# A change to a kernel

A Trainium2 kernel in Tile for eight cores. Each change is traced through the code before it is run; then its result is given, and at the end why.

## The inputs

From the reference program:

~~~python
D_MODEL = 1024
BATCH = 1
SEQ = 1024
DEPTH = 1
GRID_W = 64
CTX_LEN = 256
HEAD_DIM = 64
ATTN_HEADS = 8
ATTN_KV_HEADS = 2
GQA_GROUP = ATTN_HEADS // ATTN_KV_HEADS
RET_HEADS = 8
ATTN_WIDTH = ATTN_HEADS * HEAD_DIM
KV_WIDTH = ATTN_KV_HEADS * HEAD_DIM
RET_WIDTH = RET_HEADS * HEAD_DIM
MIX_WIDTH = ATTN_WIDTH + RET_WIDTH
IN_PROJ_WIDTH = ATTN_WIDTH + 2 * KV_WIDTH + 4 * RET_WIDTH
SPLITS = (ATTN_WIDTH, ATTN_WIDTH + KV_WIDTH, ATTN_WIDTH + 2 * KV_WIDTH,
          ATTN_WIDTH + 2 * KV_WIDTH + RET_WIDTH, ATTN_WIDTH + 2 * KV_WIDTH + 2 * RET_WIDTH,
          ATTN_WIDTH + 2 * KV_WIDTH + 3 * RET_WIDTH)
FFN_HIDDEN = -(-8 * D_MODEL // (3 * 256)) * 256
N_MOD = 6
QBLOCK = 128
RET_CHUNK = 128
ROPE_BASE = 10000.0
ATTN_SCALE = HEAD_DIM ** -0.5
EPS = 1e-6
kernel_name = 'hybrid_gqa_retention_dit_block'
_drawn_inputs = setup_float32
def setup_float32(seed: int = 0) -> dict:
    key = jax.random.key(0)
    ks = jax.random.split(key, 18)
    D = D_MODEL
    nrm = lambda k, shape: jax.random.normal(k, shape, jnp.float32)
    w = lambda k, shape, fan_in, g=1.0: nrm(k, shape) * (g * fan_in ** -0.5)
    gain = lambda k, shape: 1.0 + 0.05 * nrm(k, shape)
    gammas = 1.0 - 2.0 ** (-5.0 - jnp.arange(RET_HEADS, dtype=jnp.float32))
    base = jnp.log(-jnp.log(gammas))
    return {
        'x': nrm(ks[0], (BATCH, SEQ, D)),
        'c': nrm(ks[1], (BATCH, D)),
        'ctx': nrm(ks[2], (BATCH, CTX_LEN, D)),
        'c_ctx': nrm(ks[3], (D,)),
        'w_mod': w(ks[4], (DEPTH, D, N_MOD * D), D, 0.5),
        'b_mod': 0.02 * nrm(ks[5], (DEPTH, N_MOD * D)),
        'g_pre_mix': gain(ks[6], (DEPTH, D)),
        'g_post_mix': gain(ks[7], (DEPTH, D)),
        'g_pre_ffn': gain(ks[8], (DEPTH, D)),
        'g_post_ffn': gain(ks[9], (DEPTH, D)),
        'w_in': w(ks[10], (DEPTH, D, IN_PROJ_WIDTH), D),
        'q_norm_g': gain(ks[11], (DEPTH, HEAD_DIM)),
        'k_norm_g': gain(ks[12], (DEPTH, HEAD_DIM)),
        'ret_decay_fwd': base + 0.1 * nrm(ks[13], (DEPTH, RET_HEADS)),
        'ret_decay_bwd': base + 0.1 * nrm(ks[14], (DEPTH, RET_HEADS)),
        'w_out': w(ks[15], (DEPTH, MIX_WIDTH, D), MIX_WIDTH),
        'w_ffn_in': w(ks[16], (DEPTH, D, 2 * FFN_HIDDEN), D),
        'w_ffn_out': w(ks[17], (DEPTH, FFN_HIDDEN, D), FFN_HIDDEN),
    }
def setup_float32(seed=0):
    import zlib
    import numpy as np
    out = dict(_drawn_inputs(seed))
    spreads = {}
    factors = {'g_post_mix': 3.746,
     'g_pre_ffn': 2.991,
     'g_post_ffn': 3.8,
     'q_norm_g': 8.0,
     'k_norm_g': 8.0}
    for name, (base, spread) in spreads.items():
        noise = np.random.default_rng([zlib.crc32(name.encode()), seed]).standard_normal(out[name].shape)
        drawn = base * np.exp(spread * noise) if base else spread * noise
        out[name] = __import__('jax').numpy.asarray(drawn.astype(out[name].dtype))
    for name, factor in factors.items():
        out[name] = (out[name] * factor).astype(out[name].dtype)
    return out
def setup_inputs():
    return {k: jnp.asarray(v).astype(jnp.bfloat16) for k, v in setup_float32(0).items()}
~~~

## The kernel

This version passes the check below.

~~~python
import numpy as np
import concourse.bass as bass
from concourse import mybir
BF = mybir.dt.bfloat16
H16 = mybir.dt.float16
F32 = mybir.dt.float32
ACT = mybir.ActivationFunctionType
OP = mybir.AluOpType
AX = mybir.AxisListType
ET = mybir.EngineType
EPS = 1e-6
D = 1024
HID = 2816
ALL = [list(range(8))]
DEPTH = 3
WBUFS = 17
def input_shard_spec():
    eight = ("core_a", "core_b", "hbm")
    return {
        "x": (None, eight, None),
        "c": (None, eight),
        "c_ctx": (eight,),
        "w_mod": (None, eight, None),
    }
def _tables():
    import ml_dtypes
    n_freq = 16
    inv = 10000.0 ** (-np.arange(n_freq, dtype=np.float64) / n_freq)
    pos = np.arange(1024)
    ang = np.concatenate([(pos // 64)[:, None] * inv, (pos % 64)[:, None] * inv], axis=1)
    c, s = np.cos(ang), np.sin(ang)
    rope = np.concatenate([c, c, -s, s], axis=1).astype(np.float32)
    p = np.arange(128, dtype=np.float32)
    j, i = np.meshgrid(p, p, indexing="ij")
    posrow = np.concatenate([np.tile(p + 1, (64, 1)), np.tile(128 - p, (64, 1))], axis=0)
    posc = -np.stack([127 - p, p, 255 - p, 127 - p, p, 128 + p, p, p], axis=1)
    tab = np.concatenate([np.eye(128), np.maximum(i - j, 0), np.maximum(j - i, 0), posrow, posc], axis=1)
    return rope, tab.astype(ml_dtypes.bfloat16)
def kernel(tc, ins, outs):
    nc = tc.nc
    V, S, G, T = nc.vector, nc.scalar, nc.gpsimd, nc.tensor
    out = outs[0]
    rope_np, tab_np = _tables()
    rope_d = nc.inline_tensor(rope_np, name="rope_tab")
    tab_d = nc.inline_tensor(tab_np, name="const_tab")
    with (
        tc.sbuf_pool(name="cst", bufs=1) as cp,
        tc.sbuf_pool(name="wts", bufs=WBUFS) as wp,
        tc.sbuf_pool(name="wrk", bufs=2) as kp,
        tc.psum_pool(name="ps", bufs=8) as pp,
    ):
        n = [0]
        def sb(shape, dt, name, tag=None):
            return cp.tile(shape, dt, name=name, tag=tag or name)
        def tmp(shape, dt, tag, bufs=2):
            n[0] += 1
            return kp.tile(shape, dt, name=f"{tag}_{n[0]}", tag=tag, bufs=bufs)
        def psB(shape=(128, 512), dt=F32, hint="psB"):
            n[0] += 1
            return pp.tile(list(shape), dt, name=f"{hint}{n[0]}", tag="B", bufs=8)
        modr = sb([128, 8, 32], F32, "modr")
        modr2 = sb([128, 8, 32], F32, "modr2")
        KX = sb([65, 8, 256], H16, "KX")
        VX = sb([128, 8, 130], BF, "VX")
        KVr = sb([128, 8, 64], BF, "KVr")
        STr = sb([128, 8, 64], BF, "STr")
        OUTr = [sb([128, 8, 256], BF, f"OUTr{i}") for i in range(4)]
        with (
            tc.collective(
                replica_groups=ALL,
                shared_outs=[modr[:], modr2[:], KX[0:64], VX[:], KVr[:], STr[:]] + [o[:] for o in OUTr],
                sems=10,
            ) as cc,
            tc.manual_schedule(engines={ET.PE, ET.Activation, ET.DVE, ET.Pool, ET.SP}),
        ):
            sems = list(cc.sems)
            def bcast(dst, src, repeat=None, rearrange=None):
                s = sems.pop(0)
                kw = dict(repeat=repeat) if repeat else dict(rearrange=rearrange)
                inc = cc.remote_dma_broadcast_einops(dst, src, remote_sem=s, **kw)
                cc.wait_inc(s, inc, acquire=[dst])
            issued = []
            def dep(d, on, why):
                tc.add_manual_dep(d.ins, on.ins.name, mybir.DependencyInfo(mybir.DependencyClass.Sync, mybir.DependencyReason.DATA), reason=why)
            def wload(dst, src, after=None):
                d = nc.sync.dma_start(out=dst, in_=src)
                if len(issued) >= DEPTH:
                    dep(d, issued[-DEPTH], "pace the weight stream")
                if after is not None:
                    dep(d, after, "behind an exchange")
                issued.append(d)
            def wtile():
                n[0] += 1
                return wp.tile([128, 2048], BF, name=f"w{n[0]}", tag="w")
            def wpiece(src, after=None):
                t = wtile()
                wload(t[:].rearrange("p (k n) -> p k n", k=src.shape[1]) if len(src.shape) == 3 else t[:], src, after)
                return t
            def wblock(src, c0, after=None):
                return [wpiece(src[:, 4 * h:4 * h + 4, c0:c0 + 512], after if h == 0 else None) for h in range(2)]
            wmod = ins["w_mod"][0]
            win = ins["w_in"][0].rearrange("(k p) n -> p k n", p=128)
            wo = ins["w_out"][0].rearrange("(k p) n -> p k n", p=128)
            ccol = sb([128, 2], BF, "ccol")
            nc.sync.dma_start(out=ccol[:, 0:1], in_=ins["c"][:, :].rearrange("o p -> p o"))
            S.dma_start(out=ccol[:, 1:2], in_=ins["c_ctx"][:].unsqueeze(1))
            wm1 = wpiece(wmod[:, 0:2048])
            xt = sb([128, D], BF, "xt")
            nc.sync.dma_start(out=xt[:], in_=ins["x"][0])
            vecs = sb([80, 128], BF, "vecs")
            nc.sync.dma_start(out=vecs[0:48, :], in_=ins["b_mod"][0].rearrange("(r q) -> r q", q=128))
            for i, g in enumerate(("g_pre_mix", "g_post_mix", "g_pre_ffn", "g_post_ffn")):
                nc.sync.dma_start(out=vecs[48 + 8 * i:56 + 8 * i, :], in_=ins[g][0].rearrange("(r q) -> r q", q=128))
            S.preload_act_table_set("natural_log_exp_and_others")
            tab = sb([128, 520], BF, "tab")
            S.dma_start(out=tab[:], in_=tab_d[:, :])
            dec = sb([128, 18], BF, "dec")
            S.dma_start(out=dec[:, 0:8], in_=ins["ret_decay_fwd"][0].partition_broadcast(128))
            S.dma_start(out=dec[:, 8:16], in_=ins["ret_decay_bwd"][0].partition_broadcast(128))
            gqk = sb([128, 128], BF, "gqk")
            pid = nc.gpsimd.partition_id()
            ropet = sb([128, 128], F32, "ropet")
            G.dma_start(out=ropet[:], in_=rope_d[bass.ds(pid * 128, 128), :])
            G.dma_start(out=dec[:, 16:17], in_=ins["ret_decay_fwd"][0, bass.ds(pid, 1)].partition_broadcast(128))
            G.dma_start(out=dec[:, 17:18], in_=ins["ret_decay_bwd"][0, bass.ds(pid, 1)].partition_broadcast(128))
            KC = sb([65, 2, 256], H16, "KC")
            vpay = sb([128, 2, 65], BF, "vpay")
            VC = sb([128, 2, 2, 65], BF, "VC")
            V.memset(KX[64:65], 1.0)
            V.memset(KC[64:65], 1.0)
            V.memset(vpay[:, :, 64:65], 1.0)
            V.memset(VC[:, :, :, 64:65], 1.0)
            epst = sb([128, 1], F32, "epst")
            V.memset(epst[:], EPS)
            onet = sb([128, 1], F32, "onet")
            V.memset(onet[:], 1.0)
            ln8 = sb([128, 1], F32, "ln8")
            V.memset(ln8[:], float(np.log(0.125)))
            ident = tab[:, 0:128]
            identh = sb([128, 128], H16, "identh")
            def warm(ps, count):
                w = ps.shape[-1] if len(ps.shape) == 2 else None
                for _ in range(count):
                    T.matmul(ps[:, 0:512], ident, tab[:, 0:512], start=True, stop=True, skip_group_check=True)
            def rstd(ss, width):
                r = tmp([128, width], F32, f"rstd{width}", bufs=4)
                m = tmp([128, width], F32, f"ms{width}", bufs=4)
                S.activation(m[:], ss, ACT.Ln, bias=epst[:])
                S.activation(r[:], m[:], ACT.Exp, scale=-0.5)
                return r
            def sumsq(src, s):
                junk = tmp([128, D], BF, "junk", bufs=1)
                S.activation(junk[:, 0:src.shape[-1]], src, ACT.Square, scale=1.0 / 32, accum_out=s)
            csil = sb([128, 2], BF, "csil")
            ce = sb([128, 2], F32, "ce")
            S.activation(ce[:], ccol[:], ACT.Exp, scale=-1.0)
            V.tensor_scalar(ce[:], ce[:], 1.0, None, OP.add)
            V.reciprocal(ce[:], ce[:])
            V.tensor_tensor(csil[:], ce[:], ccol[:], OP.mult)
            V.tensor_copy(identh[:], ident)
            psm = psB([128, 16, 2])
            for b in range(16):
                T.matmul(psm[:, b, :], wm1[:, b * 128:(b + 1) * 128], csil[:], start=(b == 0), stop=True, skip_group_check=True)
            mod1 = sb([128, 32], F32, "mod1")
            gate = V.tensor_copy(mod1[:], psm[:].rearrange("p a b -> p (a b)"))
            bcast(modr[:], mod1[:], repeat="R p f -> S p R f")
            w_kv = [wtile()]
            for hf in range(2):
                wload(w_kv[0][:, 1024 * hf:1024 * hf + 1024].rearrange("p (k n) -> p k n", k=4), win[:, 4 * hf:4 * hf + 4, 512:768], gate)
            nc.sync.dma_start(out=gqk[:, 64:128], in_=ins["k_norm_g"][0].partition_broadcast(128))
            nc.sync.dma_start(out=gqk[:, 0:64], in_=ins["q_norm_g"][0].partition_broadcast(128))
            w_qa = wblock(win, 0)
            ct = sb([128, 2, D], BF, "ct", tag="s4a")
            wload(ct[:], ins["ctx"][0].rearrange("(t p) d -> p t d", p=128))
            def xhat(src):
                s = tmp([128, 1], F32, "ss", bufs=4)
                sumsq(src, s[:])
                r = rstd(s[:], 1)
                xh = tmp([128, D], H16, "xh", bufs=3)
                V.tensor_scalar(xh[:], src, r[:], None, OP.mult)
                return xh
            def transposes(xh):
                pt = psB([128, 8, 128], H16)
                for k in range(8):
                    T.transpose(pt[:, k, :], xh[:, k * 128:(k + 1) * 128], identh[:])
                return pt
            chT = sb([128, 8, 2, 128], H16, "chT")
            xh = xhat(xt[:])
            vT = sb([128, 80], F32, "vT")
            ptv = psB([128, 80], BF)
            T.transpose(ptv[:], vecs[0:80, :], tab[0:80, 0:80])
            S.activation(vT[:], ptv[:], ACT.Copy)
            ptx = [psB([128, 4, 128], H16) for _ in range(2)]
            for k in range(8):
                T.transpose(ptx[k // 4][:, k % 4, :], xh[:, k * 128:(k + 1) * 128], identh[:])
            m1 = sb([128, 2, 8, 2], F32, "m1")
            V.tensor_reduce(m1[:].rearrange("p a k v -> p (a k v)"), modr[:].rearrange("p r f -> p f r"), AX.X, OP.add)
            V.tensor_tensor(m1[:].rearrange("p a k v -> p (a k) v"), m1[:].rearrange("p a k v -> p (a k) v"),
                            vT[:, 0:16].unsqueeze(2).to_broadcast([128, 16, 2]), OP.add)
            Am = sb([128, 8, 2], F32, "Am")
            V.scalar_tensor_tensor(Am[:], m1[:, 1], 1.0, vT[:, 48:56].unsqueeze(2).to_broadcast([128, 8, 2]), OP.add, OP.mult)
            hT = sb([128, 8, 128], H16, "hT", tag="s2b")
            hcT = sb([128, 8, 256], H16, "hcT", tag="s4c")
            for k in range(8):
                if k < 4:
                    V.tensor_scalar(hT[:, k, :], ptx[0][:, k, :], Am[:, k, 0:1], m1[:, 0, k, 0:1], OP.mult, OP.add)
                else:
                    S.activation(hT[:, k, :], ptx[1][:, k - 4, :], ACT.Identity, scale=Am[:, k, 0:1], bias=m1[:, 0, k, 0:1])
            lg = sb([128, 18], F32, "lg")
            S.activation(lg[:, 0:16], dec[:, 0:16], ACT.Exp)
            lgcol = sb([128, 8], F32, "lgcol")
            A1 = sb([128, 8, 128], F32, "A1", tag="s4b")
            A2 = sb([128, 8, 128], F32, "A2", tag="s4a")
            D1 = sb([128, 8, 128], F32, "D1", tag="hid")
            b3 = lambda ap, m: ap.unsqueeze(m).to_broadcast([128, 8, 128])
            G.tensor_copy(lgcol[0:64, :], lg[0:64, 0:8])
            G.tensor_copy(lgcol[64:128, :], lg[64:128, 8:16])
            G.tensor_tensor(A1[:], b3(tab[:, 128:256], 1), b3(lg[:, 0:8], 2), OP.mult)
            Cq, Sq, Ck, Sk = (sb([128, 64], H16, f"rt{i}") for i in range(4))
            def rope_tab(Ct, St, o):
                V.tensor_tensor(Ct[:], ropet[:, 0:64], gqk[:, o:o + 64], OP.mult)
                V.tensor_tensor(St[:, 0:32], ropet[:, 64:96], gqk[:, o + 32:o + 64], OP.mult)
                V.tensor_tensor(St[:, 32:64], ropet[:, 96:128], gqk[:, o:o + 32], OP.mult)
            crs = []
            def ctx_stat(t):
                s = tmp([128, 1], F32, "ss", bufs=4)
                sumsq(ct[:, t, :], s[:])
                crs.append(rstd(s[:], 1))
            def ctx_hat(t):
                xh = tmp([128, D], H16, "xh", bufs=3)
                V.tensor_scalar(xh[:], ct[:, t, :], crs[t][:], None, OP.mult)
                ch.append(xh)
            ch = []
            rope_tab(Ck, Sk, 64)
            V.tensor_scalar(gqk[:, 0:64], gqk[:, 0:64], 0.125, None, OP.mult)
            rope_tab(Cq, Sq, 0)
            gkh = sb([128, 64], H16, "gkh")
            G.tensor_copy(gkh[:], gqk[:, 64:128])
            posc = sb([128, 8], F32, "posc")
            G.tensor_copy(posc[:], tab[:, 512:520])
            ropeb = sb([128, 2, 128], BF, "ropeb")
            G.tensor_copy(ropeb[:, 0, :], ropet[:])
            G.tensor_scalar(ropeb[:, 1, :], ropet[:], 0.125, None, OP.mult)
            def proj(w, ncol, lhs=None, pre=0):
                ps = psB([128, 512], hint="proj")
                warm(ps, pre)
                for k in range(8):
                    if len(w) == 2:
                        r = w[k // 4][:, (k % 4) * 512:(k % 4) * 512 + 512]
                    else:
                        r = w[0][:, k * 256:(k + 1) * 256]
                    T.matmul(ps[:, 0:ncol], hT[:, k, :] if lhs is None else lhs(k), r, start=(k == 0), stop=(k == 7))
                return ps
            def heads(ap):
                return ap.rearrange("p (h e) -> p h e", e=64)
            def squares(ps, H):
                sq = tmp([128, H, 64], F32, f"sq{H}", bufs=1 if H > 2 else 3)
                S.activation(sq[:], ps, ACT.Square, scale=0.125)
                return sq
            def head_ss(sq, H):
                ss = tmp([128, H], F32, f"ssh{H}", bufs=4)
                V.tensor_reduce(ss[:], sq[:], AX.X, OP.add)
                return ss
            def rope(dst, src, Ct, St, H, dt, tag, E=V):
                t1 = tmp([128, H, 64], dt, f"{tag}1", bufs=1)
                t2 = tmp([128, H, 64], dt, f"{tag}2", bufs=1)
                E.tensor_tensor(t1[:], src, Ct.unsqueeze(1).to_broadcast([128, H, 64]), OP.mult)
                for h in range(2):
                    E.tensor_tensor(t2[:, :, 32 * h:32 * h + 32], src[:, :, 32 - 32 * h:64 - 32 * h],
                                    St[:, 32 * h:32 * h + 32].unsqueeze(1).to_broadcast([128, H, 32]), OP.mult)
                E.tensor_tensor(dst, t1[:], t2[:], OP.add)
            pk = proj(w_kv, 256, pre=3)
            sq = squares(heads(pk[:, 0:128]), 2)
            kraw = tmp([128, 2, 64], H16, "kraw")
            S.activation(kraw[:], heads(pk[:, 0:128]), ACT.Copy)
            ss = head_ss(sq, 2)
            r = rstd(ss[:], 2)
            g_v = V.tensor_copy(vpay[:, :, 0:64], heads(pk[:, 128:256]))
            krope = tmp([128, 2, 64], H16, "krope")
            rope(krope[:], kraw[:], Ck[:], Sk[:], 2, H16, "rk")
            kn = tmp([128, 2, 64], H16, "kn")
            g_k = V.tensor_tensor(kn[:], krope[:], r[:].unsqueeze(2).to_broadcast([128, 2, 64]), OP.mult)
            pq = proj(w_qa, 512)
            sqq = squares(heads(pq[:]), 8)
            qraw = tmp([128, 8, 64], H16, "qraw", bufs=1)
            S.activation(qraw[:], heads(pq[:]), ACT.Copy)
            pt = psB([64, 2, 128], H16)
            for h in range(2):
                T.transpose(pt[:, h, :], kn[:, h, :], identh[:])
            kpay = sb([64, 256], H16, "kpay")
            V.tensor_copy(kpay[:], pt[:].rearrange("p a b -> p (a b)"))
            bcast(KX[0:64], kpay[:], repeat="R p f -> S p R f")
            bcast(VX[:], vpay[:].rearrange("p a b -> p (a b)"), repeat="R p f -> S p R f")
            w_kr = wblock(win, 1280)
            w_vr = wblock(win, 1792, g_k)
            w_own = sb([128, 8, 128], BF, "w_own")
            G.dma_start(out=w_own[:, :, 0:64], in_=win[:, :, bass.ds(pid * 64 + 1280, 64)])
            G.dma_start(out=w_own[:, :, 64:128], in_=win[:, :, bass.ds(pid * 64 + 1792, 64)])
            G.tensor_tensor(A2[:], b3(tab[:, 256:384], 1), b3(lg[:, 8:16], 2), OP.mult)
            G.tensor_tensor(A1[:], A1[:], A2[:], OP.add)
            G.tensor_tensor(D1[:], b3(tab[:, 384:512], 1), b3(lgcol[:], 2), OP.mult)
            w_gr = wblock(win, 2304)
            w_qr = wblock(win, 768)
            wm2 = [wpiece(wmod[:, 2048 * (1 + i):2048 * (2 + i)]) for i in range(2)]
            w_o = [wblock(wo, 512 * b) for b in range(2)]
            ssq = head_ss(sqq, 8)
            rq = rstd(ssq[:], 8)
            for t in range(2):
                ctx_stat(t)
            qrope = tmp([128, 8, 64], H16, "qrope", bufs=1)
            rope(qrope[:], qraw[:], Cq[:], Sq[:], 8, H16, "rq")
            qn = tmp([128, 8, 64], H16, "qn", bufs=1)
            V.tensor_tensor(qn[:], qrope[:], rq[:].unsqueeze(2).to_broadcast([128, 8, 64]), OP.mult)
            def context_h(ks, E):
                for k in ks:
                    src = chT[:, k].rearrange("p t q -> p (t q)")
                    if E is S:
                        S.activation(hcT[:, k, :], src, ACT.Identity, scale=Am[:, k, 1:2], bias=m1[:, 0, k, 1:2])
                    else:
                        E.tensor_scalar(hcT[:, k, :], src, Am[:, k, 1:2], m1[:, 0, k, 1:2], OP.mult, OP.add)
            dcT = sb([128, 8, 128], BF, "dcT")
            mask = sb([128, 8, 128], BF, "mask")
            def spin(count):
                warm(psB(hint="wm"), count)
            krr = sb([128, 8, 64], BF, "krr")
            kd = sb([128, 8, 2, 64], BF, "kd", tag="s2c")
            wk = sb([128, 8, 2], F32, "wk")
            vr = sb([128, 8, 64], BF, "vr")
            krw = tmp([128, 8, 64], BF, "krw", bufs=1)
            def ret_k():
                pkr = proj(w_kr, 512)
                S.activation(krw[:], heads(pkr[:]), ACT.Copy)
                rope(krr[:], krw[:], ropeb[:, 1, 0:64], ropeb[:, 1, 64:128], 8, BF, "rr", E=G)
                for d in range(2):
                    S.activation(wk[:, :, d], lg[:, 8 * d:8 * d + 8], ACT.Exp, scale=posc[:, d:d + 1])
                for d in range(2):
                    G.tensor_tensor(kd[:, :, d, :], krr[:], wk[:, :, d:d + 1].to_broadcast([128, 8, 64]), OP.mult)
            vrw = tmp([128, 8, 64], BF, "vrw", bufs=1)
            vsum = tmp([128, 8], F32, "vsum", bufs=1)
            QT = sb([65, 8, 128], H16, "QT")
            for hf in range(2):
                pt = psB([64, 4, 128], H16)
                for h in range(4):
                    T.transpose(pt[:, h, :], qn[:, 4 * hf + h, :], identh[:])
                if hf == 0:
                    V.tensor_copy(QT[0:64, 0:4], pt[:])
                else:
                    S.activation(QT[0:64, 4:8], pt[:], ACT.Copy)
            for t in range(2):
                ctx_hat(t)
            def ctx_T(t):
                ptc = transposes(ch[t])
                S.activation(chT[:, :, t, :], ptc[:], ACT.Copy)
            E1 = tmp([128, 8, 128], BF, "xh", bufs=3)
            def masks():
                S.activation(E1[:], A1[:], ACT.Exp, scale=-1.0)
                S.activation(dcT[:], D1[:], ACT.Exp, scale=-1.0)
                G.tensor_tensor(mask[:], E1[:], ident.unsqueeze(1).to_broadcast([128, 8, 128]), OP.add)
            def ret_v():
                pvr = proj(w_vr, 512)
                S.activation(vrw[:], heads(pvr[:]), ACT.Copy)
            def ret_vc():
                V.tensor_reduce(vsum[:], vrw[:], AX.X, OP.add)
                V.tensor_scalar(vsum[:], vsum[:], 1.0 / 64, None, OP.mult)
                G.tensor_tensor(vr[:], vrw[:], vsum[:].unsqueeze(2).to_broadcast([128, 8, 64]), OP.subtract)
            KXv = KX[:].rearrange("p r (v t) -> p r v t", v=2)
            mx3 = sb([128, 8, 3], F32, "mx3")
            mxn = sb([128, 8], H16, "mxn")
            def score_x(h, bs=(0, 1)):
                for b in bs:
                    ps = psB(hint="S")
                    T.matmul(ps[:], QT[0:64, h, :], KXv[0:64, 4 * b:4 * b + 4, h // 4, :], start=True, stop=True)
                    V.tensor_reduce(mx3[:, h, b:b + 1], ps[:], AX.X, OP.max)
            def score_c(h2):
                ps = psB([128, 2, 256], hint="SC")
                for u in range(2):
                    h = 2 * h2 + u
                    T.matmul(ps[:, u, :], QT[0:64, h, :], KC[0:64, h // 4, :], start=(u == 0), stop=True, skip_group_check=True)
                V.tensor_reduce(mx3[:, 2 * h2:2 * h2 + 2, 2], ps[:], AX.X, OP.max)
            def row_max(kv):
                hs = slice(4 * kv, 4 * kv + 4)
                mm = tmp([128, 4], F32, "mm")
                V.tensor_reduce(mm[:], mx3[:, hs, :], AX.X, OP.max)
                V.tensor_scalar(mxn[:, hs], mm[:], -1.0, None, OP.mult)
            def max_row(kv):
                hs = slice(4 * kv, 4 * kv + 4)
                pm = psB([128, 4, 128], hint="pm")
                for u in range(4):
                    T.matmul(pm[64:65, u, :], mxn[:, 4 * kv + u:4 * kv + u + 1], identh[:], start=(u == 0), stop=True, skip_group_check=True)
                S.activation(QT[64:65, hs, :], pm[64:65], ACT.Copy)
            mixT = sb([128, 8, 128], BF, "mixT")
            att = sb([128, 8, 64], BF, "att")
            def attend(kv, fill):
                hs = slice(4 * kv, 4 * kv + 4)
                po = psB([128, 4, 65], hint="po")
                pts = {}
                for kt in range(12):
                    if kt < 10:
                        ps = psB([128, 512], hint="ST")
                        kl = KC[:, kv, kt * 128:(kt + 1) * 128] if kt < 2 else KXv[:, kt - 2, kv, :]
                        T.matmul(ps[:], kl, QT[:, hs, :], start=True, stop=True)
                        PT = tmp([128, 4, 128], BF, "PT", bufs=4)
                        S.activation(PT[:], ps[:].rearrange("p (h q) -> p h q", h=4), ACT.Exp)
                        pts[kt] = PT
                    for f in fill.get(kt, ()):
                        f()
                    if kt > 1:
                        j = kt - 2
                        vv = VC[:, j, kv, :] if j < 2 else VX[:, j - 2, 65 * kv:65 * kv + 65]
                        for u in range(4):
                            T.matmul(po[:, u, :], pts[j][:, u, :], vv, start=(j == 0 and u == 0), stop=(j == 9), skip_group_check=True)
                return po
            def att_norm(kv, po):
                hs = slice(4 * kv, 4 * kv + 4)
                rs = tmp([128, 4, 1], F32, "rs")
                V.reciprocal(rs[:], po[:, :, 64:65])
                V.tensor_tensor(att[:, hs, :], po[:, :, 0:64], rs[:].to_broadcast([128, 4, 64]), OP.mult)
            def att_T(kv):
                pt = psB([128, 2, 128], BF)
                for j in range(2):
                    T.transpose(pt[:, j, :], att[:, 4 * kv + 2 * j:4 * kv + 2 * j + 2, :].rearrange("p a b -> p (a b)"), ident)
                S.activation(mixT[:, 2 * kv:2 * kv + 2, :], pt[:], ACT.Copy)
            knc = []
            def ctx_kv(t):
                pc = proj(w_kv, 256, lambda k, t=t: hcT[:, k, t * 128:(t + 1) * 128])
                sq = squares(heads(pc[:, 0:128]), 2)
                S.activation(VC[:, t, :, 0:64], heads(pc[:, 128:256]), ACT.Copy)
                ss = head_ss(sq, 2)
                cps[t] = (pc, rstd(ss[:], 2))
            cps = {}
            def ctx_kn(t):
                pc, r = cps[t]
                kc1 = tmp([128, 2, 64], H16, "kc1")
                V.tensor_tensor(kc1[:], heads(pc[:, 0:128]), r[:].unsqueeze(2).to_broadcast([128, 2, 64]), OP.mult)
                k2 = tmp([128, 2, 64], H16, "knc")
                V.tensor_tensor(k2[:], kc1[:], gkh[:].unsqueeze(1).to_broadcast([128, 2, 64]), OP.mult)
                knc.append(k2)
            def ctx_kT(t):
                pt = psB([64, 2, 128], H16)
                for h in range(2):
                    T.transpose(pt[:, h, :], knc[t][:, h, :], identh[:])
                S.activation(KC[0:64, :, t * 128:(t + 1) * 128], pt[:], ACT.Copy)
            kdc = sb([128, 2, 2, 64], BF, "kdc")
            vrc = sb([128, 2, 64], BF, "vrc")
            vcs = sb([128, 2], F32, "vcs")
            stf = sb([128, 8, 64], F32, "stf", tag="s2e")
            stb = sb([128, 8, 64], BF, "stb")
            wc = sb([128, 2, 2], F32, "wc")
            gam = sb([128, 1], F32, "gam")
            def own_tables():
                S.activation(lg[:, 16:18], dec[:, 16:18], ACT.Exp)
                for d in range(2):
                    S.activation(gam[64 * d:64 * d + 64, :], lg[64 * d:64 * d + 64, 16 + d:17 + d], ACT.Exp, scale=-128.0)
                    for t in range(2):
                        S.activation(wc[:, d, t:t + 1], lg[:, 16 + d:17 + d], ACT.Exp, scale=posc[:, 2 + 2 * d + t:3 + 2 * d + t], bias=ln8[:])
            def own_proj(t):
                po = psB([128, 128])
                for k in range(8):
                    T.matmul(po[:], hcT[:, k, t * 128:(t + 1) * 128], w_own[:, k, :], start=(k == 0), stop=(k == 7))
                for d in range(2):
                    S.activation(kdc[:, t, d, :], po[:, 0:64], ACT.Copy, scale=wc[:, d, t:t + 1])
                ops_[t] = po
            ops_ = {}
            def own_v(t):
                po = ops_[t]
                V.tensor_reduce(vcs[:, t:t + 1], po[:, 64:128], AX.X, OP.add)
                V.tensor_scalar(vcs[:, t:t + 1], vcs[:, t:t + 1], 1.0 / 64, None, OP.mult)
                V.tensor_scalar(vrc[:, t, :], po[:, 64:128], vcs[:, t:t + 1], None, OP.subtract)
            def own_state():
                st0 = psB([128, 64])
                for t in range(2):
                    T.matmul(st0[:], kdc[:, t].rearrange("p a b -> p (a b)"), vrc[:, t, :], start=(t == 0), stop=(t == 1))
                S.activation(stf[0:64, 0, :], st0[0:64, :], ACT.Copy)
                S.activation(stf[64:128, 0, :], st0[64:128, :], ACT.Copy)
            def send_kv():
                pkv = psB([128, 8, 64])
                for h in range(8):
                    T.matmul(pkv[:, h, :], kd[:, h].rearrange("p a b -> p (a b)"), vr[:, h, :], start=(h == 0), stop=True, skip_group_check=True)
                kvs = sb([128, 8, 64], BF, "kvs")
                S.activation(kvs[:], pkv[:], ACT.Copy)
                bcast(KVr[:], kvs[:], rearrange="R p S f -> S p R f")
            KVs = sb([128, 8, 64], BF, "KVs")
            def order_kv():
                G.tensor_copy(KVs[0:64], KVr[0:64])
                G.tensor_copy(KVs[64:128], KVr[64:128, ::-1, :])
            def scan():
                for c in range(7):
                    V.scalar_tensor_tensor(stf[:, c + 1, :], stf[:, c, :], gam[:], KVs[:, c, :], OP.mult, OP.add)
                V.tensor_copy(stb[0:64], stf[0:64])
                V.tensor_copy(stb[64:128], stf[64:128, ::-1, :])
                bcast(STr[:], stb[:], rearrange="R p S f -> S p R f")
            qrr = sb([128, 8, 64], BF, "qrr")
            qq = sb([128, 8, 2, 64], BF, "qq", tag="s2c")
            kT = sb([128, 4, 128], BF, "kTr")
            qT = sb([128, 8, 128], BF, "qTr", tag="s2d")
            qdT = sb([128, 8, 128], BF, "qdT")
            inn = sb([128, 2, 4, 128], BF, "inn")
            mod2 = sb([128, 32], F32, "mod2")
            gs = sb([128, 512], F32, "gs")
            def ret_q():
                pqr = proj(w_qr, 512)
                qrw = tmp([128, 8, 64], BF, "krw", bufs=1)
                S.activation(qrw[:], heads(pqr[:]), ACT.Copy)
                rope(qrr[:], qrw[:], ropeb[:, 0, 0:64], ropeb[:, 0, 64:128], 8, BF, "rr", E=G)
                G.tensor_copy(qq[:], qrr[:].unsqueeze(2).to_broadcast([128, 8, 2, 64]))
            def mod_2():
                psm = psB([128, 32])
                for b in range(32):
                    T.matmul(psm[:, b:b + 1], wm2[b // 16][:, (b % 16) * 128:(b % 16) * 128 + 128], csil[:, 0:1], start=(b == 0), stop=True, skip_group_check=True)
                S.activation(mod2[:], psm[:], ACT.Copy)
                bcast(modr2[:], mod2[:], repeat="R p f -> S p R f")
            th = tmp([128, 512], F32, "sl")
            gp = []
            def gate_p():
                pg = proj(w_gr, 512)
                gp.append(pg)
                V.tensor_scalar(th[:], pg[:], -80.0, None, OP.max)
            def gate_s():
                S.activation(th[:], th[:], ACT.Exp, scale=-1.0)
                S.activation(th[:], th[:], ACT.Ln, bias=onet[:])
                S.activation(th[:], th[:], ACT.Exp, scale=-1.0)
            def gate_m():
                V.tensor_tensor(gs[:], th[:], gp[0][:], OP.mult)
            def ret_kT():
                pt = psB([128, 4, 128], BF)
                for j in range(4):
                    T.transpose(pt[:, j, :], krr[:, 2 * j:2 * j + 2, :].rearrange("p a b -> p (a b)"), ident)
                S.activation(kT[:], pt[:], ACT.Copy)
            def ret_qT():
                pt = psB([128, 8, 128], BF)
                for h in range(8):
                    T.transpose(pt[:, h, :], qq[:, h].rearrange("p a b -> p (a b)"), ident)
                V.tensor_copy(qT[:], pt[:])
                V.tensor_tensor(qdT[:], qT[:], dcT[:], OP.mult)
            def inner(par):
                pi = psB([128, 4, 128])
                rows = slice(64 * par, 64 * par + 64)
                for j in range(4):
                    T.matmul(pi[:, j, :], kT[rows, j, :], qT[rows, 2 * j + par, :], start=(j == 0), stop=True, skip_group_check=True)
                V.tensor_tensor(inn[:, par], pi[:], mask[:].rearrange("p (j t) q -> p t j q", t=2)[:, par], OP.mult)
            m2 = sb([128, 32], F32, "m2")
            gmf = sb([128, 2, 8], BF, "gmf")
            Af = sb([128, 8], F32, "Af")
            def mod_2sum():
                V.tensor_reduce(m2[:], modr2[:].rearrange("p r f -> p f r"), AX.X, OP.add)
                V.tensor_tensor(m2[:], m2[:], vT[:, 16:48], OP.add)
                V.tensor_tensor(gmf[:, 0, :], m2[:, 0:8], vT[:, 56:64], OP.mult)
                V.tensor_tensor(gmf[:, 1, :], m2[:, 24:32], vT[:, 72:80], OP.mult)
                V.scalar_tensor_tensor(Af[:], m2[:, 16:24], 1.0, vT[:, 64:72], OP.add, OP.mult)
            def grow_mm(g):
                r = []
                for b in range(2):
                    ps = psB(hint="gr")
                    r.append(ps)
                    for k in range(4):
                        T.matmul(ps[:, 128 * k:128 * k + 128], gmf[:, g, 4 * b + k:4 * b + k + 1].to_broadcast([128, 128]), ident, start=(k == 0), stop=True, skip_group_check=True)
                return r
            def grow_ev(g, r):
                t = sb([128, D], BF, f"Grow{g}")
                for b in range(2):
                    V.tensor_copy(t[:, 512 * b:512 * b + 512], r[b][:])
                Grow.append(t)
            def grow(g):
                grow_ev(g, grow_mm(g))
            Grow = []
            prs = {}
            def ret_out():
                pr = psB([128, 8, 64])
                prs[0] = pr
                for h in range(8):
                    T.matmul(pr[:, h, :], inn[:, h % 2, h // 2, :], vr[:, h, :], start=(h == 0), stop=False, skip_group_check=True)
                for h in range(8):
                    T.matmul(pr[:, h, :], qdT[:, h, :], STr[:, h, :], start=False, stop=True, skip_group_check=True)
                prs[1] = squares(pr[:], 8)
            score_x(0)
            score_x(1)
            score_x(2)
            ret_k()
            score_x(3)
            ctx_T(0)
            ctx_T(1)
            own_tables()
            context_h((0, 1, 2, 3), V)
            context_h((4, 5, 6, 7), S)
            score_x(4)
            ret_v()
            masks()
            ctx_kv(0)
            score_x(5, (0,))
            ret_vc()
            ctx_kn(0)
            ctx_kv(1)
            score_x(5, (1,))
            ctx_kn(1)
            own_proj(0)
            own_proj(1)
            score_x(6)
            ctx_kT(0)
            ctx_kT(1)
            send_kv()
            score_c(0)
            score_c(1)
            row_max(0)
            gate_p()
            own_v(0)
            max_row(0)
            score_x(7)
            score_c(2)
            score_c(3)
            own_v(1)
            row_max(1)
            gate_s()
            gate_m()
            ret_q()
            po0 = attend(0, {2: [own_state, order_kv, scan], 3: [lambda: max_row(1)], 5: [ret_kT], 7: [mod_2]})
            att_norm(0, po0)
            po1 = attend(1, {1: [mod_2sum], 2: [ret_qT], 3: [lambda: att_T(0)], 4: [lambda: inner(0)], 5: [lambda: inner(1)], 6: [lambda: grow(0)]})
            ret_out()
            att_norm(1, po1)
            att_T(1)
            ss = head_ss(prs[1], 8)
            r = rstd(ss[:], 8)
            prg = sb([128, 8, 64], F32, "prg", tag="s2e")
            V.tensor_tensor(prg[:], prs[0][:], heads(gs[:]), OP.mult)
            retb = sb([128, 512], BF, "retb")
            V.tensor_tensor(heads(retb[:]), prg[:], r[:].unsqueeze(2).to_broadcast([128, 8, 64]), OP.mult)
            pm = [psB(hint="op") for _ in range(2)]
            def out_half(half, b):
                for k4 in range(4):
                    T.matmul(pm[b][:], mixT[:, 4 * half + k4, :], w_o[b][half][:, 512 * k4:512 * k4 + 512],
                             start=(half == 0 and k4 == 0), stop=(half == 1 and k4 == 3))
            out_half(0, 0)
            out_half(0, 1)
            pt = psB([128, 4, 128], BF)
            for j in range(4):
                T.transpose(pt[:, j, :], retb[:, 128 * j:128 * j + 128], ident)
            S.activation(mixT[:, 4:8, :], pt[:], ACT.Copy)
            out_half(1, 0)
            out_half(1, 1)
            xn = sb([128, D], F32, "xn", tag="s4a")
            nres = sb([128, D], F32, "nres", tag="s4b")
            def rstd_pair(srcs):
                p = tmp([128, 2], F32, "pair")
                sumsq(srcs[0], p[:, 0:1])
                sumsq(srcs[1], p[:, 1:2])
                e = tmp([128, 1], F32, "paire")
                V.tensor_scalar(e[:], p[:, 0:1], EPS, None, OP.add)
                m = tmp([128, 1], F32, "ms1", bufs=4)
                r = tmp([128, 1], F32, "rstd1", bufs=4)
                S.activation(m[:], p[:, 1:2], ACT.Ln, bias=e[:])
                S.activation(r[:], m[:], ACT.Exp, scale=-0.5)
                return r
            hv = [slice(0, 512), slice(512, 1024)]
            r = rstd_pair([pm[0][:], pm[1][:]])
            for b in range(2):
                V.tensor_tensor(nres[:, hv[b]], pm[b][:], Grow[0][:, hv[b]], OP.mult)
            for b in range(2):
                V.scalar_tensor_tensor(xn[:, hv[b]], nres[:, hv[b]], r[:], xt[:, hv[b]], OP.mult, OP.add)
            r = rstd_pair([xn[:, hv[0]], xn[:, hv[1]]])
            g1 = grow_mm(1)
            spin(14)
            xh = tmp([128, D], H16, "xh", bufs=3)
            V.tensor_scalar(xh[:, 0:512], xn[:, 0:512], r[:], None, OP.mult)
            S.activation(xh[:, 512:1024], xn[:, 512:1024], ACT.Copy, scale=r[:])
            hfT = sb([128, 8, 128], H16, "hfT", tag="s2a")
            for hf in range(2):
                pt = psB([128, 4, 128], H16)
                for k in range(4):
                    T.transpose(pt[:, k, :], xh[:, 512 * hf + k * 128:512 * hf + (k + 1) * 128], identh[:])
                for u in range(4):
                    k = 4 * hf + u
                    if hf:
                        S.activation(hfT[:, k, :], pt[:, u, :], ACT.Identity, scale=Af[:, k:k + 1], bias=m2[:, 8 + k:9 + k])
                    else:
                        V.tensor_scalar(hfT[:, k, :], pt[:, u, :], Af[:, k:k + 1], m2[:, 8 + k:9 + k], OP.mult, OP.add)
            S.preload_act_table(ACT.Silu)
            grow_ev(1, g1)
            wi = ins["w_ffn_in"][0].rearrange("(k p) n -> p k n", p=128)
            wf = ins["w_ffn_out"][0].rearrange("(k p) n -> p k n", p=128)
            hid = sb([128, 22, 128], BF, "hid")
            for j in range(6):
                nt = 4 if j < 5 else 2
                wab = []
                for o in (0, HID):
                    c0 = o + 512 * j
                    wab.append(wblock(wi, c0) if nt == 4 else [wpiece(wi[:, :, c0:c0 + 256])])
                pab = [psB([128, nt, 128]), psB([128, nt, 128])]
                for ab in range(2):
                    for t in range(nt):
                        for k in range(8):
                            if nt == 4:
                                l = wab[ab][k // 4][:, (k % 4) * 512 + t * 128:(k % 4) * 512 + t * 128 + 128]
                            else:
                                l = wab[ab][0][:, k * 256 + t * 128:k * 256 + t * 128 + 128]
                            T.matmul(pab[ab][:, t, :], l, hfT[:, k, :], start=(k == 0), stop=(k == 7))
                sl = tmp([128, nt, 128], F32, "sl")
                S.activation(sl[:], pab[0][:], ACT.Silu)
                V.tensor_tensor(hid[:, 4 * j:4 * j + nt, :], sl[:], pab[1][:], OP.mult)
            S.preload_act_table_set("natural_log_exp_and_others")
            py = [psB(hint="y") for _ in range(2)]
            for j in range(11):
                w2 = wpiece(wf[:, 2 * j:2 * j + 2, :])
                for u in range(2):
                    k = 2 * j + u
                    for b in range(2):
                        T.matmul(py[b][:], hid[:, k, :], w2[:, 1024 * u + 512 * b:1024 * u + 512 * b + 512],
                                 start=(k == 0), stop=(k == 21))
            r = rstd_pair([py[0][:], py[1][:]])
            for b in range(2):
                V.tensor_tensor(nres[:, hv[b]], py[b][:], Grow[1][:, hv[b]], OP.mult)
            yo = sb([128, D], BF, "yo", tag="s2b")
            for q in range(4):
                cs = slice(256 * q, 256 * q + 256)
                V.scalar_tensor_tensor(yo[:, cs], nres[:, cs], r[:], xn[:, cs], OP.mult, OP.add)
                bcast(OUTr[q][:], yo[:, cs], repeat="R p f -> S p R f")
            for q in range(4):
                nc.sync.dma_start(out=out[0].rearrange("(r p) d -> p r d", p=128)[:, :, 256 * q:256 * q + 256], in_=OUTr[q][:])
~~~

## The check

Each version is built for the chip and then run in the instruction-level simulator with its race detector on. The run must end, and the outputs must be finite and agree with the reference within bounds. A version can fail by a data race, a semaphore race, a deadlock, NaN or inf, wrong values, a read of memory that it has not written, or a refusal by the build. The simulator fills memory that was never written with NaN and refuses most reads of bytes that still belong to an earlier tile. Tile gives a tile its slot at its first write; tiles of one tag take their slots in the order in which the code first writes them, while other ready work may be reordered; a deadlock over slots is found when the kernel is built.

## Change 1, to the kernel above

~~~diff
--- before.py
+++ after.py
@@ -1,6 +1,7 @@
 import numpy as np
 import concourse.bass as bass
 from concourse import mybir
+from concourse.libnrt import PhysicalAddress, get_dma_mask_from_physical, logical_to_physical_core_id
 BF = mybir.dt.bfloat16
 H16 = mybir.dt.float16
 F32 = mybir.dt.float32
@@ -64,7 +65,7 @@
         VX = sb([128, 8, 130], BF, "VX")
         KVr = sb([128, 8, 64], BF, "KVr")
         STr = sb([128, 8, 64], BF, "STr")
-        OUTr = [sb([128, 8, 256], BF, f"OUTr{i}") for i in range(4)]
+        OUTr = [sb([128, 7, 256], BF, f"OUTr{i}") for i in range(4)]
         with (
             tc.collective(
                 replica_groups=ALL,
@@ -712,6 +713,19 @@
             for q in range(4):
                 cs = slice(256 * q, 256 * q + 256)
                 V.scalar_tensor_tensor(yo[:, cs], nres[:, cs], r[:], xn[:, cs], OP.mult, OP.add)
-                bcast(OUTr[q][:], yo[:, cs], repeat="R p f -> S p R f")
-            for q in range(4):
-                nc.sync.dma_start(out=out[0].rearrange("(r p) d -> p r d", p=128)[:, :, 256 * q:256 * q + 256], in_=OUTr[q][:])
+            ov = out[0].rearrange("(r p) d -> p r d", p=128)
+            for arm in tc.SwitchCoreId([ET.Pool, ET.SP]):
+                rank = arm.logical % 8
+                phys = [logical_to_physical_core_id(arm.logical - rank + i, arm.node_id_4, trn_type="TRN2") for i in range(8)]
+                engines = [get_dma_mask_from_physical(p, phys[0]) for p in phys]
+                if rank == 0:
+                    for q in range(4):
+                        nc.sync.dma_start(out=ov[:, 0, 256 * q:256 * q + 256], in_=yo[:, 256 * q:256 * q + 256])
+                    for q in range(4):
+                        cc.wait_inc(sems[q], sum(bin(m).count("1") for m in engines[1:]), acquire=[OUTr[q][:]])
+                        nc.sync.dma_start(out=ov[:, 1:8, 256 * q:256 * q + 256], in_=OUTr[q][:])
+                else:
+                    pa = PhysicalAddress.from_phys(phys[0], node_id=arm.node_id_4)
+                    for q in range(4):
+                        cc.remote_dma(OUTr[q][:, rank - 1, :], yo[:, 256 * q:256 * q + 256], remote_sem=sems[q], pid=pa.pnc,
+                                      routing_id=pa.rid, dma_engine_mask=engines[rank])
~~~

### Trace

1. Hunks in order.
 - Import: adds `PhysicalAddress`, `get_dma_mask_from_physical` and `logical_to_physical_core_id`.
 - `OUTr`: four tiles go from [128, 8, 256] to [128, 7, 256] BF, still in `shared_outs`.
 - Tail: the four `bcast(OUTr[q][:], ...)` calls and the four unconditional stores go. A switch over cores on Pool and SP replaces them. Rank 0 stores its own `yo`, waits on `sems[q]` and stores the seven received blocks. The other ranks issue `cc.remote_dma` into `OUTr[q][:, rank - 1, :]`.

2. Are four semaphores left when the tail indexes `sems[0]` to `sems[3]`? `sems=10` creates ten, and `bcast` pops one per call. Calls traced before the tail are `modr`, `KX[0:64]`, `VX` outside functions, then `KVr` in `send_kv`, `STr` in `scan`, and `modr2` in `mod_2`. `send_kv` is called once, `scan` once through fill entry 2 of `attend(0, ...)`, and `mod_2` once through entry 7. That is six pops, so indices 0 to 3 are the original sems 6 to 9. The tail no longer pops, so every arm of the traced switch sees the same list. Had the arms called `bcast`, the second arm would have run out. No wait of an earlier exchange uses these four, so earlier increments cannot satisfy them.

3. Do the shapes agree? `yo` is [128, 1024] BF. For q=0 the slice is columns 0:256, for q=2 512:768, for q=3 768:1024, each [128, 256]. `ov` is [128, 8, 1024], so `ov[:, 0, ...]` is [128, 256] and `ov[:, 1:8, ...]` is [128, 7, 256], equal to `OUTr[q][:]`. For the senders, rank 1 writes index 0, rank 4 writes 3, rank 7 writes 6. Index i is stored to block i+1, so rank r lands in rows 128r to 128r+127. The largest index, 6, is inside seven. Both sides are BF, so no cast is asked of the DMA.

4. Is block r really rank r's tokens? The removed broadcast used `repeat="R p f -> S p R f"`, with R indexing the sender, and stored R as the row block. Rope rows come from `rope_d[bass.ds(pid * 128, 128), :]`, and the state exchange also uses the core number as the chunk. `rank = arm.logical % 8` is that number for the one group `list(range(8))`. The order is kept.

5. Is every byte of `OUTr` on rank 0 written before it is read? For each q, seven senders each fill one distinct [128, 256] block, and 7 × 256 = 1792 elements per partition is the whole tile. The own block is not sent. It goes straight from `yo` to `ov[:, 0, ...]`. No location is written twice, so no two senders meet on the same bytes.

6. Can the wait on `sems[q]` be met early? The wait is for `sum(bin(m).count("1") for m in engines[1:])`. Sender r passes `dma_engine_mask=engines[rank]`, where `engines[i]` is computed from `(phys[i], phys[0])` in both arms. Take a mask of k_r bits: the Trainium skill's page on DMA says each participating engine's last descriptor is a strongly ordered +1 that lands after that engine's data. If each masked engine posts one, sender r contributes k_r, and the target is the sum over r = 1 to 7. Partial contributions add up, but the target is the grand total, so it is reached only when every engine of every sender has posted.

7. The same page warns that two DMAs in flight on one semaphore can pass an intermediate wait early. Does that apply? Seven transfers share `sems[q]`, but there is only one wait, and it asks for all increments. Different q use different semaphores, so q=1 cannot complete the count of q=0. The warning concerns waits below the total. The remaining assumption is that `remote_dma` posts exactly one increment per mask bit. Its body is not printed, so a mismatch there, which would hang or release early, cannot be judged.

8. Is `yo` complete before it leaves? Four `V.scalar_tensor_tensor(yo[:, cs], ...)` writes on VectorE come before the switch in code order. Rank 0's SP stores and the senders' DMAs read the same `yo` under that name, and the dependency is drawn from the tile access. The switch covers Pool and SP, neither of which produces `yo`; the stores and sends in the arms wait on VectorE, and VectorE never waits on the arm. `yo` uses tag `s2b`, formerly `hT`, whose last reads are the projections, long finished. No later tile takes that slot.

9. Is there a waiting cycle? Rank 0 stores its own four quarters, waits on `sems[0]`, stores, and so on through `sems[3]`. Senders have no `wait_inc` in their arms and issue q=0 to q=3 in order. No sender needs anything from rank 0 in the tail. On ranks 1 to 7, `sems[0..3]` are neither incremented nor waited on, because the removed broadcasts took both their increments and their waits with them. No wait remains without a source.

10. Can a remote write reach `OUTr` on rank 0 before it owns the space? The tags `OUTr0` to `OUTr3` are unique in `cst` with one buffer, and the tiles are in `shared_outs`, so no earlier tile held them by tag. Earlier traffic into rank 0 goes to other tiles. The receiving read is behind `acquire=[OUTr[q][:]]`. The store of quarter q then depends on that acquire.

11. Are the engines and memories legal? SP issues SBUF to DRAM, and the sends go from SBUF to another core's SBUF. No PSUM operand appears. No DMA transpose exists anywhere in this kernel (all `T.transpose` are on TensorE), so the hang that the Trainium skill's page on debugging hangs describes, crossbar transposes beside remote writes, has no trigger. SBUF shrinks by 4 × 512 bytes per partition.

12. What of the output on ranks 1 to 7? Before, every core stored all eight blocks. Now only rank 0 writes `out`. If the comparison takes each core's own copy, seven of them would hold unwritten memory and show NaN. The printed lines do not say which core's output is read; `input_shard_spec` describes inputs only. On rank 0 the result is whole: block 0 locally, blocks 1 to 7 from the senders.

13. Do the addresses point at rank 0? `phys` lists the group from `arm.logical - rank`, so `phys[0]` is the group's first core in every arm. `pa` is built from `phys[0]` with the arm's node, and `pid=pa.pnc`, `routing_id=pa.rid` go with it. The destination is the same in all seven sending arms. The helpers are not printed, but their use is consistent between sender and receiver.

14. Weighing. Indices, coverage, semaphore supply, ordering and the absence of a cycle all close on printed lines. The riskiest new access is rank 0's read of `OUTr[q][:]`, closed by `cc.wait_inc(sems[q], sum(...), acquire=[OUTr[q][:]])`, whose target equals the combined masks. Two open points remain: the increment convention of `remote_dma`, and whether outputs of other ranks are compared, which would show as NaN. Neither is shown to fail, so the forecast is a pass with that reserve.

Verdict before the run: it passes the check (chance of passing: 66 in 100).

### Result

The version passed the check.

## Why change 1 passed

A near version read memory that it had not written, or went out of bounds:

~~~text
concourse.bass_interp.WorkerFailure: Worker process crashed during simulation: 2 (exit code 1), 3 (exit code 1), 4 (exit code 1), 5 (exit code 1), 6 (exit code 1), 7 (exit code 1), 8 (exit code 1)
Worker 2 raised RuntimeError: Attempt to read data for sbuf tensor OUTr0_112 (id: 12) accessed memory that's uninitialized
(The other workers' errors are in this exception's `raised`, and on stderr.)
~~~

From that version to this one:

~~~diff
--- before.py
+++ after.py
@@ -714,21 +714,18 @@
                 cs = slice(256 * q, 256 * q + 256)
                 V.scalar_tensor_tensor(yo[:, cs], nres[:, cs], r[:], xn[:, cs], OP.mult, OP.add)
-            for arm in tc.SwitchCoreId([ET.Pool]):
+            ov = out[0].rearrange("(r p) d -> p r d", p=128)
+            for arm in tc.SwitchCoreId([ET.Pool, ET.SP]):
                 rank = arm.logical % 8
                 phys = [logical_to_physical_core_id(arm.logical - rank + i, arm.node_id_4, trn_type="TRN2") for i in range(8)]
-                masks_ = [get_dma_mask_from_physical(p, phys[0]) for p in phys]
+                engines = [get_dma_mask_from_physical(p, phys[0]) for p in phys]
                 if rank == 0:
                     for q in range(4):
-                        cc.wait_inc(sems[q], sum(bin(m).count("1") for m in masks_[1:]), acquire=[OUTr[q][:]])
+                        nc.sync.dma_start(out=ov[:, 0, 256 * q:256 * q + 256], in_=yo[:, 256 * q:256 * q + 256])
+                    for q in range(4):
+                        cc.wait_inc(sems[q], sum(bin(m).count("1") for m in engines[1:]), acquire=[OUTr[q][:]])
+                        nc.sync.dma_start(out=ov[:, 1:8, 256 * q:256 * q + 256], in_=OUTr[q][:])
                 else:
                     pa = PhysicalAddress.from_phys(phys[0], node_id=arm.node_id_4)
                     for q in range(4):
                         cc.remote_dma(OUTr[q][:, rank - 1, :], yo[:, 256 * q:256 * q + 256], remote_sem=sems[q], pid=pa.pnc,
-                                      routing_id=pa.rid, dma_engine_mask=masks_[rank])
-            ov = out[0].rearrange("(r p) d -> p r d", p=128)
-            for q in range(4):
-                cs = slice(256 * q, 256 * q + 256)
-                S.dma_start(out=ov[:, 0, cs], in_=yo[:, cs])
-            for q in range(4):
-                cs = slice(256 * q, 256 * q + 256)
-                nc.sync.dma_start(out=ov[:, 1:8, cs], in_=OUTr[q][:])
+                                      routing_id=pa.rid, dma_engine_mask=engines[rank])
~~~

The easiest place to break is the read of `OUTr[q]`. The change leaves seven cores without data in that tile: every sender targets `phys[0]`, so only rank 0's copy is filled, by blocks `rank - 1` from 0 to 6. The rule that an unwritten byte may as a rule not be read comes from the checker.

The near version placed `nc.sync.dma_start(out=ov[:, 1:8, cs], in_=OUTr[q][:])` after the switch, so all eight cores ran it. Its message lists workers 2 to 8, and worker 2 read `OUTr0_112` uninitialized; seven of the eight workers failed, as many as there are ranks without data. Where arms announce different totals on one semaphore, the join pads the arms that announce less up to the largest, so a store after it is let through there without any data having come.

The passing version moves both stores under `if rank == 0:`. There `cc.wait_inc(sems[q], sum(bin(m).count("1") for m in engines[1:]), acquire=[OUTr[q][:]])` comes directly before the store that reads the acquired tile. The call only declares the count; the store waits for it. That count is the number of set bits in the seven masks with which the senders send, so no partial arrival meets it. A run on a chip: not run.

The trace in hindsight. Steps 5 and 6 carry the forecast: the seven blocks fill rank 0's tile and the target is the sum of all masks. The near version's actual failure, a read of `OUTr` on ranks 1 to 7, is only approached by step 12.

Step 9 is false in "`sems[0..3]` are neither incremented nor waited on": the join pads those arms to rank 0's total, and announced counts are waited for at the kernel's end. Its "waits on `sems[0]`" is false as an executed wait: `wait_inc` only declares, and the store reading `OUTr[0]` waits. Step 1's "waits on `sems[q]`" is false in the same way.

The pass settles that one increment per mask bit matches here, and that the check accepts `out` written by rank 0 alone. Steps 6, 12 and 13 rested on unprinted code.

To carry over. When an exchange to all cores becomes a gather to one, check that every read of the receive tile sits in the receiver's arm and follows an acquire whose count covers all senders.
